# A change to a kernel

A Trainium2 kernel in Tile. Each change is traced through the code before it is run; then its result is given, and at the end why.

## The inputs

From the reference program:

~~~python
D_MODEL = 1024
BATCH = 1
SEQ = 256
DEPTH = 2
GRID_W = 64
N_EVEN = (DEPTH + 1) // 2
N_ODD = DEPTH // 2
D_FF = 4 * D_MODEL
NORM_EPS = 1e-6
SSD_HEAD_DIM = 64
SSD_WIDTH = D_MODEL
SSD_HEADS = SSD_WIDTH // SSD_HEAD_DIM
SSD_GROUPS = 2
SSD_STATE = 128
SSD_CONV = 5
SSD_CHUNK = 128
SSD_CONV_CH = SSD_WIDTH + 2 * SSD_GROUPS * SSD_STATE
NA_HEAD_DIM = 64
NA_WIDTH = D_MODEL
NA_HEADS = NA_WIDTH // NA_HEAD_DIM
NA_KH_MAX = 8
NA_KW = 16
AB_IN = SSD_WIDTH + SSD_CONV_CH + 2 * SSD_HEADS + 3 * NA_WIDTH
AB_MIX = SSD_WIDTH + NA_WIDTH
ML_HEADS = 8
ML_DV = 2 * D_MODEL // ML_HEADS
ML_DK = ML_DV // 2
ML_CHUNK = 128
ML_WIDTH = ML_HEADS * ML_DV
ML_QK = ML_HEADS * ML_DK
ML_IN = 2 * ML_QK + 2 * ML_WIDTH + 4 * ML_HEADS
kernel_name = "hybrid_ssd_natten_mlstm_encoder"
_first_inputs = setup_inputs
_narrow_inputs = setup_inputs
~~~

The reference program's inputs, by name, type and shape:

~~~text
x: float32 [1, 256, 1024]
c: float32 [1, 1024]
ada_w: float32 [2, 1024, 6144]
ada_b: float32 [2, 6144]
norm_g: float32 [2, 4, 1024]
mlp_w1: float32 [2, 1024, 4096]
mlp_w2: float32 [2, 4096, 1024]
ab_w_in: float32 [1, 1024, 5664]
ab_conv_w: float32 [1, 5, 1536]
ab_conv_b: float32 [1, 1536]
ab_dt_bias: float32 [1, 2, 16]
ab_a_log: float32 [1, 2, 16]
ab_d_skip: float32 [1, 16]
ab_ssd_norm: float32 [1, 1024]
ab_rpb: float32 [1, 16, 15, 31]
ab_w_out: float32 [1, 2048, 1024]
ml_w_in: float32 [1, 1024, 6176]
ml_gate_b: float32 [1, 4, 8]
ml_head_norm: float32 [1, 2048]
ml_w_out: float32 [1, 2048, 1024]
~~~

## The kernel

This version passes the check below. Parts that the changes do not touch are left out, as marked.

~~~python
from collections import defaultdict, deque
from contextlib import ExitStack
import numpy as np
import concourse.bass as bass
import concourse.tile as tile
from concourse import mybir
from concourse._compat import with_exitstack
F32 = mybir.dt.float32
F32R = mybir.dt.float32r
BF16 = mybir.dt.bfloat16
AF = mybir.ActivationFunctionType
ALU = mybir.AluOpType
AX = mybir.AxisListType
PSUM = bass.MemoryType.PSUM
P = 128
D = 1024
KT = D // P
NT = 2
SEQ = 256
EPS = 1e-6
NEG = -1.0e30
LOW = 1.0e-17
LN_LOW = float(np.log(LOW))
RAW_BUFS = 3
SPLIT_AHEAD = 2
SPLIT_BUFS = 3
START_PE = (4, 2, 2, 1, 0)
WARM = 3
SCRIPT = """S0 W0 e0 l1 V0 l2 f12 S1 p0 e1 S2 W1 q0 V1 S3 p1 W2 V2 e2 l1 S4 q1 S5 p2 W3 v3 e3 l2 S6 W4 p3 q2 q3 V4 w5 S7
p4 V5 p5 W6 e4 q4 v6 W7 V7 q5 p6 p7 q6 q7"""
START_ORDER = "awaaawwaawawawww"
RAW_TAGS = (0, 0, 1, 0, 0, 0, 1, 0)
MLP_FROM, MLP_TO = 2, 15
SUB_LEAD = 250
# ... lines 35 to 43 left out
LEADS = (125, 75, 50, 75)
class Trunk:
    def __init__(self, ctx, tc, io):
# ... lines 47 to 49 left out
        pool = lambda name, bufs, **kw: ctx.enter_context(tc.tile_pool(name=name, bufs=bufs, **kw))
        self.const = pool("const", 1)
# ... lines 52 to 54 left out
        self.big = pool("big", 1)
# ... lines 56 to 69 left out
    def bank(self):
        self.flip ^= 1
        if self.flip or self.only_sd:
            return self.sd.tile([P, 512], F32, name="sd")
        return self.yp.tile([P, 512], F32, name="yp")
    def abank(self):
        return self.acc.tile([P, 512], F32, name="acc")
    @staticmethod
    def step(q):
        while q:
            try:
                next(q[0])
                return
            except StopIteration:
                q.popleft()
    def adv(self, n):
        na, nb = n if isinstance(n, tuple) else (n, n)
        for i in range(max(na, nb)):
            if i < na:
                self.step(self.qa)
            if i < nb:
                self.step(self.qb)
    def drain(self):
        while self.qa or self.qb:
            self.adv(1)
    def drain_a(self):
        while self.qa:
            self.step(self.qa)
    def slab(self, ap, nh=2, hw=1024, bufs=None, ada=None, tag=None):
        self.slabs.append((ap, nh, hw, bufs, ada, tag, LEADS[self.stage]))
        self.count += 1 if ada else nh
    def event(self, fn, keys=(), side=0):
        self.events.append((fn, tuple(keys), side, self.count))
    def w(self, ap, fn, side=1, nh=2, hw=1024, bufs=None):
        n = len(self.slabs)
        base = self.count
        self.slab(ap, nh, hw, bufs)
        total = self.count
        for h in range(nh):
            self.count = base + h + 1
            self.event(lambda part, h=h: fn(h, *part[0]), [(n, h)], side)
        self.count = total
    def group(self, aps, bufs, fn):
        keys = []
        for ap, b in zip(aps, bufs):
            keys += [(len(self.slabs), 0), (len(self.slabs), 1)]
            self.slab(ap, bufs=b)
        self.event(fn, keys)
    def ada(self, ap, fn, tag=None):
        self.slab(ap, ada=fn, tag=tag)
    def call(self, fn):
        self.event(lambda parts: fn())
    def run(self):
# ... lines 123 to 126 left out
        def load():
            while queue:
# ... lines 129 to 133 left out
                if isinstance(tag, tuple):
                    raw = [self.tmp.tile([P, 1024], F32, name=v, bufs=b) for v, b in tag]
                    for h in range(nh):
                        nc.sync.dma_start(out=raw[h][:, :hw], in_=ap[:, h * hw:(h + 1) * hw])
                else:
                    raw = self.big.tile([P, 2048], F32, name=tag) if tag else self.rawp.tile([P, 2048], F32,
# ... lines 140 to 146 left out
        def prep(n, h, lead=None):
# ... lines 148 to 155 left out
            if bufs:
                if h == 0:
                    wide[n] = [self.big.tile([P, 2048], F32R, name=b) for b in bufs]
                wh, wl = (v[:, h * hw:(h + 1) * hw] for v in wide[n])
            else:
                wh = self.whp.tile([P, 1024], F32R, name="wh")[:, :hw]
                wl = self.wlp.tile([P, 1024], F32R, name="wl")[:, :hw]
            src = raw[h][:, :hw] if isinstance(raw, list) else raw[:, h * hw:(h + 1) * hw]
            with self.tc.high_priority(self.slabs[n][6] if lead is None else lead):
                cuts = 2 if n in self.wait else 1
                for c in range(cuts):
                    cs = slice(c * hw // cuts, (c + 1) * hw // cuts)
# ... lines 168 to 182 left out
    def mm_ws(self, out, wh, wl, xh, xl, nk=KT):
        mm = self.nc.tensor.matmul
        for k in range(nk):
            a, b = wh[:, k * P:(k + 1) * P], wl[:, k * P:(k + 1) * P]
            mm(out=out, lhsT=a, rhs=xh[:, k, :], start=(k == 0), stop=False)
            mm(out=out, lhsT=a, rhs=xl[:, k, :], start=False, stop=False)
            mm(out=out, lhsT=b, rhs=xh[:, k, :], start=False, stop=(k == nk - 1))
    def mm_as(self, outs, n0, wh, wl, xh, xl, first, last):
        mm = self.nc.tensor.matmul
        n = len(outs)
        trio = ((xh, wh), (xh, wl), (xl, wh))
        idx = [(i, j) for j in range(n) for i in range(3)] if last else [(i, j) for i in range(3) for j in range(n)]
        for i, j in idx:
            x, w = trio[i]
            mm(out=outs[j], lhsT=x, rhs=w[:, n0 + j * 512:n0 + (j + 1) * 512], start=first and i == 0,
               stop=last and i == 2)
    def setup(self):
        nc, io, const = self.nc, self.io, self.const
        def vec(name, shape, src):
            t = const.tile(shape, F32, name=name)
            self.late.append((t, src))
            return t
        self.late = []
        self.cT = vec("cT", [P, KT], io["c"])
        self.x = const.tile([P, NT, D], F32, name="x")
        xv = io["x"].rearrange("(t p) d -> p t d", p=P)
        for t in range(NT):
            self.late.append((self.x[:, t, :], xv[:, t, :]))
        self.ab_f = vec("ab_f", [P, KT, 2], io["ada_b_f"])
        self.ng_f = vec("ng_f", [P, KT], io["norm_g_f"])
# ... lines 213 to 220 left out
        th = const.tile([P, KT], F32, name="cth")
        nc.scalar.activation(out=th, in_=self.cT, func=AF.Tanh, scale=0.5)
        nc.vector.scalar_tensor_tensor(out=th, in0=th, scalar=1.0, in1=self.cT, op0=ALU.add, op1=ALU.mult)
        self.cond = const.tile([P, KT], F32, name="cond")
        nc.vector.tensor_scalar(out=self.cond, in0=th, scalar1=0.5, scalar2=None, op0=ALU.mult)
        ones = const.tile([P, P], F32, name="ones")
        nc.vector.memset(ones, 1.0)
        self.nhalf = const.tile([P, 2], F32, name="nhalf")
        nc.vector.memset(self.nhalf, -0.5)
        def mask(name, cm, pat, cmp):
            m = const.tile([P, P], F32, name=name)
            nc.gpsimd.affine_select(out=m, in_=ones, pattern=[[pat, P]], base=0, channel_multiplier=cm,
                                    compare_op=cmp, fill=0.0)
            return m
        self.ident = mask("ident", 1, -1, ALU.is_equal)
        self.m_le = mask("m_le", -1, 1, ALU.is_ge)
        self.m_ge = mask("m_ge", 1, -1, ALU.is_ge)
        self.m_gt = mask("m_gt", 1, -1, ALU.is_gt)
        self.m_lt = mask("m_lt", -1, 1, ALU.is_gt)
        self.ones = ones
        self.onesr = const.tile([P, P], F32R, name="onesr")
        nc.vector.tensor_copy(out=self.onesr, in_=ones)
        pick = const.tile([48, 16], F32, name="pick")
        nc.vector.memset(pick, 0.0)
        for r in (0, 32):
            nc.gpsimd.affine_select(out=pick[r:r + 16], in_=pick[r:r + 16], pattern=[[-1, 16]], base=0,
                                    channel_multiplier=1, compare_op=ALU.not_equal, fill=1.0)
        self.pick = const.tile([48, 16], F32R, name="pickr")
        nc.vector.tensor_copy(out=self.pick, in_=pick)
        self.identr = const.tile([P, P], F32R, name="identr")
        nc.vector.tensor_copy(out=self.identr, in_=self.ident)
        self.onezero = const.tile([P, 2], F32, name="onezero")
        nc.vector.memset(self.onezero[:, 0:1], 1.0)
        nc.vector.memset(self.onezero[:, 1:2], 0.0)
    def load_late(self):
        for t, src in self.late:
            self.nc.sync.dma_start(out=t, in_=src)
        self.late = []
    def setup_late(self):
        nc = self.nc
        self.load_late()
        nc.vector.tensor_scalar(out=self.convw, in0=self.convw, scalar1=0.5, scalar2=None, op0=ALU.mult)
        nc.vector.tensor_scalar(out=self.convb, in0=self.convb, scalar1=0.5, scalar2=None, op0=ALU.mult)
        nc.scalar.activation(out=self.nea, in_=self.nea, func=AF.Exp)
        nc.vector.tensor_scalar(out=self.nea, in0=self.nea, scalar1=-1.0, scalar2=None, op0=ALU.mult)
    def row_parts(self, hi_lo, rows, src):
        nc = self.nc
        nc.vector.tensor_copy(out=hi_lo[0:rows], in_=src)
        nc.vector.tensor_tensor(out=hi_lo[32:32 + rows], in0=src, in1=hi_lo[0:rows].bitcast(F32), op=ALU.subtract)
    def add_ada(self, layer, j, where):
        st = {}
        def slab(s):
            def fn(raw):
                nc = self.nc
                if s == 0:
                    acc = st["acc"] = self.tmp.tile([P, D], F32, name="ada", bufs=1)
                    nc.gpsimd.memset(acc, 0.0)
                    nc.scalar.dma_start(out=acc[0:1, :], in_=self.io["ada_b"][layer, j])
                    if j % 3:
                        st["g"] = self.tmp.tile([P, D], F32, name="bc", bufs=1)
# ... lines 281 to 290 left out
        for s in range(4):
            where.append((self.io["ada_w"][layer, j, s], slab(s)))
    def ada_end(self, layer, j, acc, g):
        nc = self.nc
        out = self.tmp.tile([P, D], F32, name=("shift", "scale", "gate")[j % 3], bufs=1)
        for q in range(2):
            sl = slice(q * 512, (q + 1) * 512)
            hi = self.tmp.tile([P, 512], F32R, name="uh", bufs=3)
            lo = self.tmp.tile([P, 512], F32R, name="ul", bufs=3)
            nc.scalar.copy(out=hi, in_=acc[:, sl])
            nc.vector.tensor_tensor(out=lo, in0=acc[:, sl], in1=hi.bitcast(F32), op=ALU.subtract)
            ps = self.bank()
            nc.tensor.matmul(out=ps, lhsT=self.onesr, rhs=hi, start=True, stop=False)
            nc.tensor.matmul(out=ps, lhsT=self.onesr, rhs=lo, start=False, stop=True)
            if j % 3 == 0:
                nc.scalar.copy(out=out[:, sl], in_=ps)
# ... lines 307 to 312 left out
    def spread(self, chunks):
        q = deque()
        for l, j in chunks:
            self.add_ada(l, j, q)
        def a(n=1):
            for _ in range(n):
                if q:
                    self.ada(*q.popleft())
        return a
    def squares(self, views):
        nc = self.nc
        ss = self.tmp.tile([P, 2], F32, name="ss", bufs=4)
        for i, v in enumerate(views):
            junk = self.tmp.tile([P, 512], BF16, name="junk", bufs=1)
            nc.scalar.activation(out=junk, in_=v, func=AF.Square, scale=1.0 / 32.0, accum_out=ss[:, i:i + 1])
        return ss
    def rstd_of(self, ss):
        nc = self.nc
        r = self.tmp.tile([P, 1], F32, name="rstd", bufs=4)
        self.sum_ins = nc.vector.tensor_scalar(out=r, in0=ss[:, 0:1], scalar1=ss[:, 1:2], scalar2=EPS, op0=ALU.add,
                                               op1=ALU.add)
        nc.gpsimd.tensor_tensor(out=r, in0=r, in1=self.nhalf[:, 0:1], op=ALU.pow)
        return r
    def sub_end(self, t, banks, out=None):
# ... lines 337 to 340 left out
        m = [self.tmp.tile([P, 512], F32, name="xn", bufs=4) for _ in hs]
# ... lines 342 to 360 left out
        if t == 0:
            self.hh = self.big.tile([P, KT, SEQ], F32R, name="hh")
            self.hl = self.big.tile([P, KT, SEQ], F32R, name="hl")
        for q in range(2):
# ... lines 365 to 371 left out
            self.split_t(ps.rearrange("p (k t) -> p k t", k=4), self.hh[dst], self.hl[dst])
    def split_t(self, src, hi, lo, scale=None):
        nc = self.nc
        if scale is None:
            nc.scalar.copy(out=hi, in_=src)
            nc.vector.tensor_tensor(out=lo, in0=src, in1=hi.bitcast(F32), op=ALU.subtract)
        else:
            nc.scalar.activation(out=hi, in_=src, func=AF.Copy, scale=scale)
            nc.vector.scalar_tensor_tensor(out=lo, in0=src, scalar=scale, in1=hi.bitcast(F32),
                                           op0=ALU.mult, op1=ALU.subtract)
    def log1p(self, e, shape):
        nc = self.nc
        z = self.tmp.tile(shape, F32, name="l1p_z", bufs=1)
        w = self.tmp.tile(shape, F32, name="l1p_w", bufs=1)
# ... lines 386 to 389 left out
        p = self.tmp.tile(shape, F32, name="l1p_p", bufs=1)
# ... lines 391 to 396 left out
    def start(self):
        nc, io = self.nc, self.io
        zero = self.tmp.tile([P, 512], F32R, name="uh", bufs=3)
        def begin():
            self.only_sd = True
            self.hh = self.big.tile([P, KT, SEQ], F32R, name="hh")
            self.hl = self.big.tile([P, KT, SEQ], F32R, name="hl")
            self.xn = self.big.tile([P, NT, D], F32, name="xt")
            for t in range(NT):
                xt = self.x[:, t, :]
                r = self.rstd_of(self.squares([xt[:, :512], xt[:, 512:]]))
                nc.scalar.activation(out=self.xn[:, t, :], in_=xt, func=AF.Copy, scale=r)
            self.xc = [self.big.tile([P, 6, 260], F32, name=n) for n in ("y", "nay")]
            for v in self.xc:
                nc.gpsimd.memset(v, 0.0)
            zf = self.tmp.tile([P, 512], F32, name="s2", bufs=3)
            nc.vector.memset(zf, 0.0)
            nc.vector.scalar_tensor_tensor(out=self.ab_f[:, :, 1], in0=self.ab_f[:, :, 1], scalar=1.0, in1=self.ng_f,
                                           op0=ALU.add, op1=ALU.mult)
            nc.vector.tensor_copy(out=zero, in_=zf)
            self.cbk = [self.abank() for _ in range(4)] + [self.yp.tile([P, 512], F32, name="yp") for _ in range(2)]
            for i in range(WARM):
                for b in self.cbk:
                    nc.tensor.matmul(out=b, lhsT=zero[:, :P], rhs=zero, start=(i == 0), stop=False)
        late = deque()
        def some(n=1):
            while n and late:
                late.popleft()()
                n -= 1
        def block(kt0, nb, on_pe):
# ... lines 427 to 429 left out
            def part(s):
                def fn(raw):
                    if s == 0:
                        st["acc"] = self.tmp.tile([P, 512], F32, name="nap")[:, :wd]
# ... lines 434 to 454 left out
            def end():
                acc, cols, bank = st["acc"], st["cols"], st["bank"]
                for j in range(2 * nb):
                    mm(out=cols[:, j:j + 1], lhsT=acc[:, j * P:(j + 1) * P], rhs=self.ones[:, 0:1], start=False,
                       stop=(j == 2 * nb - 1))
                for b in range(nb):
                    for t in range(NT):
                        c0 = (kt0 + b) * P
                        nc.tensor.transpose(out=bank[b][:, (t + 2) * P:(t + 3) * P], in_=self.xn[:, t, c0:c0 + P],
                                            identity=self.ident)
                late.append(h_of)
            def h_of():
                cols, bank = st["cols"], st["bank"]
                col = self.tmp.tile([P, 2, 2], F32, name="adcol")
# ... lines 469 to 474 left out
                for b in range(nb):
                    hf = self.tmp.tile([P, SEQ], F32, name="s2", bufs=3)
# ... lines 477 to 548 left out
        def mid():
            self.qa.extend(convs[1] + convs[0])
            self.only_sd = False
            self.xt = self.big.tile([P, NT, D], F32, name="xt")
            self.bT = self.big.tile([P, 2, SEQ], F32, name="bT")
            self.cTT = self.big.tile([P, 2, SEQ], F32, name="cTT")
            self.bt = self.big.tile([P, NT, 2, P], F32, name="bt")
        self.call(mid)
    def small_unit(self, name, side):
        nc = self.nc
        def fn(h, wh, wl):
            ps = self.abank()
            self.mm_ws(ps[:, :256], wh, wl, self.hh, self.hl)
            v = self.tmp.tile([32, SEQ], F32, name="s2", bufs=3)
            nc.scalar.copy(out=v, in_=ps[0:32, :256])
            ps = self.bank()
            for t in range(NT):
                nc.tensor.transpose(out=ps[:, t * 32:(t + 1) * 32], in_=v[:, t * P:(t + 1) * P],
                                    identity=self.ident[0:32, 0:32])
            g = side(ps[:, :64].rearrange("p (t n) -> p t n", t=NT))
            next(g)
            self.qa.appendleft(g)
        self.w(self.io[name], fn, 1, 1, 1024)
    def conv_side(self, pair):
        nc = self.nc
        outs = []
        for ct, xc in pair:
            if ct < 8:
                a = self.tmp.tile([P, SEQ], F32, name="cva")
# ... lines 578 to 584 left out
        for j in range(1, 5):
            for (ct, xc), a in zip(pair, outs):
                nc.vector.scalar_tensor_tensor(out=a, in0=xc[:, j:j + SEQ], scalar=self.convw[:, ct, j:j + 1], in1=a,
                                               op0=ALU.mult, op1=ALU.add)
        yield
        for (ct, xc), a in zip(pair, outs):
            th = self.tmp.tile([P, SEQ], F32, name="s2", bufs=3)
            nc.scalar.activation(out=th, in_=a, func=AF.Tanh)
            nc.vector.scalar_tensor_tensor(out=a, in0=th, scalar=1.0, in1=a, op0=ALU.add, op1=ALU.mult)
            if ct < 10:
                ps = self.bank()
                for t in range(NT):
                    nc.tensor.transpose(out=ps[:, t * P:(t + 1) * P], in_=a[:, t * P:(t + 1) * P],
                                        identity=self.ident)
                dst = self.xt[:, :, ct * P:(ct + 1) * P] if ct < 8 else self.bt[:, :, ct - 8, :]
                pv = ps[:, :SEQ].rearrange("p (t c) -> p t c", t=NT)
                nc.scalar.copy(out=dst, in_=pv)
        yield
    def dt_side(self, ps):
        nc = self.nc
        v = self.tmp.tile([P, NT, 32], F32, name="dtv", bufs=1)
        nc.vector.tensor_tensor(out=v, in0=ps, in1=self.dtb.unsqueeze(1).broadcast_to([P, NT, 32]), op=ALU.add)
        yield
        e = self.tmp.tile([P, NT, 32], F32, name="dte", bufs=1)
        nc.scalar.activation(out=e, in_=v, func=AF.Abs)
        nc.scalar.activation(out=e, in_=e, func=AF.Exp, scale=-1.0)
        l = self.log1p(e, [P, NT, 32])
        self.dt = self.big.tile([P, NT, 32], F32, name="dt")
        nc.vector.scalar_tensor_tensor(out=self.dt, in0=v, scalar=0.0, in1=l, op0=ALU.max, op1=ALU.add)
        low = self.tmp.tile([P, NT, 32], F32, name="l1p_z", bufs=1)
        nc.gpsimd.tensor_scalar(out=low, in0=v, scalar1=-LN_LOW, scalar2=0.0, op0=ALU.add, op1=ALU.min)
        adt = self.tmp.tile([P, NT, 32], F32, name="dtv", bufs=1)
        nc.vector.tensor_tensor(out=adt, in0=self.dt, in1=self.nea.unsqueeze(1).broadcast_to([P, NT, 32]),
                                op=ALU.mult)
        yield
        ps = self.bank()
        jobs = [(self.m_le, 0, 0), (self.m_le, 1, 0), (self.m_ge, 0, 1), (self.m_ge, 1, 1),
                (self.m_gt, 0, 0), (self.m_lt, 1, 1)]
        for i, (m, c, d) in enumerate(jobs):
            nc.tensor.matmul(out=ps[:, i * 16:(i + 1) * 16], lhsT=m, rhs=adt[:, c, d * 16:(d + 1) * 16],
                             start=True, stop=True)
        cs = self.tmp.tile([P, 4, 16], F32, name="dtc", bufs=1)
        nc.vector.tensor_copy(out=cs, in_=ps[:, :64])
        dec = self.big.tile([P, 6, 16], F32, name="dec")
        nc.scalar.activation(out=dec, in_=ps[:, :96], func=AF.Exp)
        self.cum = (dec[:, 1, :], dec[:, 2, :])
        for d in range(2):
# ... lines 632 to 634 left out
        v = self.tmp.tile([P, NT, 32], F32, name="dtv", bufs=1)
        nc.vector.tensor_scalar(out=v, in0=self.dt, scalar1=LOW, scalar2=None, op0=ALU.max)
        ln = self.tmp.tile([P, NT, 32], F32, name="l1p_p", bufs=1)
        nc.scalar.activation(out=ln, in_=v, func=AF.Ln)
        e = self.tmp.tile([P, NT, 32], F32, name="dte", bufs=1)
        nc.scalar.activation(out=e, in_=ln, func=AF.Exp, scale=-1.0)
        nc.vector.tensor_tensor(out=ln, in0=ln, in1=low, op=ALU.add)
        nc.vector.tensor_tensor(out=e, in0=e, in1=v, op=ALU.mult)
        nc.vector.scalar_tensor_tensor(out=ln, in0=e, scalar=-1.0, in1=ln, op0=ALU.add, op1=ALU.add)
        phi = self.big.tile([P, 4, 16], F32, name="cs")
        nc.vector.tensor_tensor(out=phi.rearrange("p (d c) h -> p d c h", d=2),
                                in0=ln.rearrange("p c (d h) -> p d c h", d=2),
                                in1=cs.rearrange("p (d c) h -> p d c h", d=2), op=ALU.subtract)
        yield
        zf = self.tmp.tile([48, 512], F32, name="s2", bufs=3)
        nc.vector.memset(zf, 0.0)
        rows = []
        for src, name in ((cs, "csr"), (phi, "phr")):
            ps = self.bank()
            for i in range(4):
                nc.tensor.transpose(out=ps[0:16, i * P:(i + 1) * P], in_=src[:, i, :], identity=self.ident)
            r = self.big.tile([48, 512], F32R, name=name)
            nc.vector.tensor_copy(out=r, in_=zf)
            self.row_parts(r, 16, ps[0:16, :])
            rows.append(r)
        self.csr, self.phr = rows
        yield
    def ssd_side(self):
        nc = self.nc
        b64 = lambda v: v.unsqueeze(2).broadcast_to([P, 8, 64])
        v3 = lambda v: v.rearrange("p (h d) -> p h d", d=64)
        self.y = self.big.tile([P, NT, D], F32, name="y")
        ps = self.bank()
        for c in range(NT):
            for g in range(2):
                i = 2 * g + c
                nc.tensor.matmul(out=ps[:, i * P:(i + 1) * P], lhsT=self.bT[:, g, c * P:(c + 1) * P],
                                 rhs=self.cTT[:, g, c * P:(c + 1) * P], start=True, stop=True)
        cb = self.big.tile([P, 4, P], F32, name="cb")
        nc.scalar.copy(out=cb, in_=ps)
        yield
        for g in range(2):
            gs = slice(g * 512, (g + 1) * 512)
            hs = slice(g * 8, (g + 1) * 8)
            for h in range(8):
                cs = slice(g * 512 + h * 64, g * 512 + (h + 1) * 64)
                nc.scalar.activation(out=self.y[:, :, cs], in_=self.xt[:, :, cs], func=AF.Copy,
                                     scale=self.dsk[:, g * 8 + h:g * 8 + h + 1])
                if h % 4 == 3:
                    yield
            for d in range(2):
                src, dst = d, 1 - d
                xw = self.tmp.tile([P, 512], F32, name="s2", bufs=3)
                nc.vector.tensor_tensor(out=v3(xw), in0=v3(self.xt[:, src, gs]), in1=b64(self.wst[d][:, hs]),
                                        op=ALU.mult)
                ps = self.bank()
                nc.tensor.matmul(out=ps, lhsT=self.bt[:, src, g, :], rhs=xw, start=True, stop=True)
                st = self.tmp.tile([P, 512], F32, name="s2", bufs=3)
                nc.scalar.copy(out=st, in_=ps)
                ps = self.bank()
                nc.tensor.matmul(out=ps, lhsT=self.cTT[:, g, dst * P:(dst + 1) * P], rhs=st, start=True, stop=True)
                yv = self.y[:, dst, gs]
                t = self.tmp.tile([P, 512], F32, name="s2", bufs=3)
                nc.vector.tensor_tensor(out=v3(t), in0=v3(ps), in1=b64(self.cum[d][:, hs]), op=ALU.mult)
                nc.vector.tensor_tensor(out=yv, in0=yv, in1=t, op=ALU.add)
                yield
        for hp in range(8):
            g = hp // 4
            e = self.tmp.tile([P, 2, NT, 2, P], F32, name="w4")
            for d in range(2):
                ps = self.bank()
                pv = ps.rearrange("p (c i t) -> p c i t", c=NT, i=2)
                nc.tensor.matmul(out=ps, lhsT=self.identr, rhs=self.far[d].unsqueeze(1).broadcast_to([P, 4, P]),
                                 start=True, stop=False)
                for i in range(2):
                    h = 2 * hp + i
                    nc.tensor.matmul(out=pv[:, :, i, :], lhsT=self.pick[:, h:h + 1].broadcast_to([48, P]),
                                     rhs=self.csr[:, d * 256:(d + 1) * 256].rearrange("p (c t) -> p c t", c=NT),
                                     start=False, stop=False)
                for c in range(NT):
                    i0 = (2 * d + c) * P
                    nc.tensor.matmul(out=pv[:, c], lhsT=self.phr[:, i0:i0 + P],
                                     rhs=self.pick[:, 2 * hp:2 * hp + 2].unsqueeze(2).broadcast_to([48, 2, P]),
                                     start=False, stop=(c == 1))
                nc.scalar.activation(out=e[:, d], in_=pv, func=AF.Exp)
                yield
            m = self.tmp.tile([P, NT, 2, P], F32, name="rm")
            nc.vector.tensor_tensor(out=m, in0=e[:, 0], in1=e[:, 1], op=ALU.add)
            nc.vector.tensor_tensor(out=m, in0=m, in1=cb[:, 2 * g:2 * g + 2, :].unsqueeze(2).broadcast_to([P, NT, 2, P]),
                                    op=ALU.mult)
            yield
            ps = self.bank()
            for c in range(NT):
                for i in range(2):
                    h = 2 * hp + i
                    nc.tensor.matmul(out=ps[:, c * P + i * 64:c * P + (i + 1) * 64], lhsT=m[:, c, i, :],
                                     rhs=self.xt[:, c, h * 64:(h + 1) * 64], start=True, stop=True)
            yv = self.y[:, :, hp * P:(hp + 1) * P]
            nc.vector.tensor_tensor(out=yv, in0=ps[:, :256].rearrange("p (c d) -> p c d", c=2), in1=yv, op=ALU.add)
            yield
    def na_qk_unit(self, j, which):
        nc = self.nc
        def fn(h, wh, wl):
            if h == 0:
                self.qkps = self.abank()
                if which == 0:
                    self.qk = self.tmp.tile([P, 2, 2, SEQ], F32, name="qk")
            ps = self.qkps[:, h * 256:(h + 1) * 256]
            self.mm_ws(ps, wh, wl, self.hh, self.hl)
            if which == 0:
                nc.scalar.activation(out=self.qk[:, 0, h, :].rearrange("p (f r w) -> p f r w", f=2, r=4),
                                     in_=ps.rearrange("p (r f w) -> p f r w", r=4, f=2), func=AF.Copy, scale=0.125)
            else:
                nc.scalar.copy(out=self.qk[:, 1, h, :], in_=ps)
                self.qb.append(self.na_side(2 * j + h, self.qk[:, :, h, :]))
        return fn
    def na_side(self, pair, qk):
        nc = self.nc
        pts = []
        for i in range(2):
            head = 2 * pair + i
            rows = slice(i * 64, (i + 1) * 64)
            ps = self.bank()
            for f in range(2):
                nc.tensor.matmul(out=ps[:, f * 160:(f + 1) * 160], lhsT=qk[rows, 0, f * P:(f + 1) * P],
                                 rhs=qk[rows, 1, :].rearrange("p (r w) -> p r w", w=64)[:, :, f * 24:f * 24 + 40],
                                 start=True, stop=True)
            bias = self.tmp.tile([P, 320], F32, name="rpb")
            nc.sync.dma_start(out=bias, in_=self.io["rpb"][head])
            s = self.tmp.tile([P, 320], F32, name="nas")
            mx = self.tmp.tile([P, 2], F32, name="namx")
            for f in range(2):
                fs = slice(f * 160, (f + 1) * 160)
                nc.vector.tensor_tensor_reduce(out=s[:, fs], in0=ps[:, fs], in1=bias[:, fs], op0=ALU.add,
                                               op1=ALU.min, scale=-1.0, scalar=3.0e38, accum_out=mx[:, f:f + 1])
            yield
            pad = self.npad[i]
            nsum = self.tmp.tile([P, 2], F32, name="nasum")
            win = [pad[:, f].rearrange("p (r w) -> p r w", w=64)[:, :, f * 24:f * 24 + 40] for f in range(2)]
            for f in range(2):
                nc.scalar.activation(out=win[f], in_=s[:, f * 160:(f + 1) * 160].rearrange("p (r w) -> p r w", w=40),
                                     func=AF.Exp, scale=-1.0, bias=mx[:, f:f + 1], accum_out=nsum[:, f:f + 1])
            nc.vector.reciprocal(out=nsum, in_=nsum)
            for f in range(2):
# ... lines 779 to 785 left out
            pt = self.tmp.tile([P, 512], F32, name="nap")
# ... lines 787 to 789 left out
        ps = self.bank()
# ... lines 791 to 795 left out
        if pair == 0:
            while len(self.qa) > 4:
                self.step(self.qa)
            self.nay = self.big.tile([P, KT, SEQ], F32, name="nay")
# ... lines 800 to 802 left out
    def rows_mm(self, ps, t, i, wh, wl):
        ts = slice(t * P, (t + 1) * P)
        for k in range(2):
            kt = 2 * i + k
            self.mm_as([ps], k * 512, wh, wl, self.hh[:, kt, ts], self.hl[:, kt, ts], kt == 0, kt == KT - 1)
    def rows_unit(self, half, banks, evac):
        def fn(h, wh, wl):
            if half == 0 and h == 0:
                banks.extend(self.abank() for _ in range(NT))
            for t in range(NT):
                self.rows_mm(banks[t], t, 2 * half + h, wh, wl)
            if half == 1 and h == 1:
                for t in range(NT):
                    evac(t, banks[t])
        return fn
# ... lines 818 to 840 left out
    def out_mm(self, t, k, wh, wl, xh, xl, first, last):
        ts = slice(t * P, (t + 1) * P)
        self.mm_as(self.ops[t], 0, wh, wl, xh[:, ts], xl[:, ts], first, last)
    def kslab_unit(self, s, get):
        def fn(h, wh, wl):
            if s == 0 and h == 0:
                self.ops = [[self.abank() for _ in range(2)] for _ in range(NT)]
            xh, xl = get(2 * s + h)
            for t in range(NT):
                self.out_mm(t, 2 * s + h, wh, wl, xh, xl, s == 0 and h == 0, False)
        return fn
    def kslab_tail(self, aps, bufs, s, get, out=None):
        def fn(parts):
            for t in range(NT):
                ts = slice(t * P, (t + 1) * P)
                for j in range(2):
                    for i, (wh, wl) in enumerate(parts):
                        xh, xl = get(2 * s + i)
                        self.mm_as([self.ops[t][j]], j * 512, wh, wl, xh[:, ts], xl[:, ts], False, i == 3)
                with self.tc.high_priority(SUB_LEAD):
                    self.sub_end(t, self.ops[t], out)
        self.group(aps, bufs, fn)
        self.wait.add(len(self.slabs) - 1)
    def pair_t(self, rows, scale=None):
        nc = self.nc
        ps = self.bank()
        for k in range(2):
            for t in range(NT):
                nc.tensor.transpose(out=ps[:, (k * 2 + t) * P:(k * 2 + t + 1) * P], in_=rows(k, t),
                                    identity=self.ident)
        hi = self.tmp.tile([P, 2, SEQ], F32R, name="uh", bufs=3)
        lo = self.tmp.tile([P, 2, SEQ], F32R, name="ul", bufs=3)
        if scale is None:
            self.split_t(ps.rearrange("p (k t) -> p k t", k=2), hi, lo)
        else:
            for k in range(2):
                self.split_t(ps[:, k * 256:(k + 1) * 256], hi[:, k, :], lo[:, k, :], scale=scale(k))
        return hi, lo
    def pair_f(self, src):
        hi = self.tmp.tile([P, 2, SEQ], F32R, name="uh", bufs=3)
        lo = self.tmp.tile([P, 2, SEQ], F32R, name="ul", bufs=3)
        self.split_t(src, hi, lo)
        return hi, lo
    def pairs_of(self, n, make):
        pairs = {}
        def prep(s):
            if s < n and s not in pairs:
                pairs[s] = make(s)
        def get(k):
            s = k // 2
            prep(s)
            if k % 2 == 0:
                prep(s + 1)
            return tuple(v[:, k % 2, :] for v in pairs[s])
        return get
    def mixer_tail(self, ws, get, bufs):
        self.call(lambda: get(2 * len(ws) - 4))
        self.kslab_tail(ws[-2:], [None, bufs], len(ws) - 2, get)
    def layer0(self):
# ... lines 900 to 903 left out
        def begin():
            self.v = self.big.tile([P, NT, D], F32, name="v")
            self.qa.append(self.ssd_side())
            self.far = []
            for d, m in ((0, self.m_gt), (1, self.m_lt)):
                f = self.big.tile([P, P], F32R, name=f"far{d}")
                nc.vector.tensor_scalar(out=f, in0=m, scalar1=NEG, scalar2=None, op0=ALU.mult)
                self.far.append(f)
            self.npad = [self.big.tile([P, 2, SEQ], F32, name=f"np{i}") for i in range(2)]
            for v in self.npad:
                nc.gpsimd.memset(v, 0.0)
        self.call(begin)
        zss, pairs = {}, {}
        def v_evac(g):
            def evac(t, ps):
                nc.scalar.copy(out=self.v[:, t, g * 512:(g + 1) * 512], in_=ps)
            return evac
        def z_evac(g):
            def evac(t, ps):
                sl = slice(g * 512, (g + 1) * 512)
                th = self.tmp.tile([P, 512], F32, name="s2", bufs=3)
                nc.scalar.activation(out=th, in_=ps, func=AF.Tanh, scale=0.5)
                nc.vector.scalar_tensor_tensor(out=th, in0=th, scalar=1.0, in1=ps, op0=ALU.add, op1=ALU.mult)
                yv = self.y[:, t, sl]
                nc.vector.scalar_tensor_tensor(out=yv, in0=yv, scalar=0.5, in1=th, op0=ALU.mult, op1=ALU.mult)
                if t not in zss:
                    zss[t] = self.tmp.tile([P, 2], F32, name="zss")
                junk = self.tmp.tile([P, 512], BF16, name="junk", bufs=1)
                nc.scalar.activation(out=junk, in_=yv, func=AF.Square, scale=1.0 / 32.0, accum_out=zss[t][:, g:g + 1])
            return evac
        def zside():
            for t in range(NT):
                r = self.rstd_of(zss[t])
                nc.vector.scalar_tensor_tensor(out=self.y[:, t, :], in0=self.y[:, t, :], scalar=r, in1=self.snorm,
                                               op0=ALU.mult, op1=ALU.mult)
                yield
        def after_z():
            self.drain()
            self.snorm = self.big.tile([P, D], F32, name="v")
            nc.scalar.dma_start(out=self.snorm, in_=io["ssd_norm"].partition_broadcast(P))
            self.qa.append(zside())
        def make(s):
            if s < 4:
                return self.pair_f(self.nay[:, 2 * s:2 * s + 2, :])
            return self.pair_t(lambda k, t: self.y[:, t, (2 * s - 8 + k) * P:(2 * s - 7 + k) * P])
# ... lines 949 to 951 left out
        for name, sa, sb, n_ada in PLAN0:
# ... lines 953 to 958 left out
            elif kind == "z":
# ... lines 960 to 962 left out
                if i == 3:
                    self.call(after_z)
            else:
                self.w(w_out[i], self.kslab_unit(i, get), steps)
            a(n_ada)
        self.mixer_tail(w_out, get, ("xt", "v"))
    def mlp(self, layer, ada_js, head_bufs, out=None):
        nc, io = self.nc, self.io
        us = {}
        def head_evac(t, ps):
            m = self.tmp.tile([P, 512], F32, name="rm")
# ... lines 974 to 978 left out
            for j in range(2):
                if t == 0:
                    us[j] = tuple(self.tmp.tile([P, 2, SEQ], F32R, name=n, bufs=3) for n in ("uh", "ul"))
# ... lines 982 to 986 left out
        def w1(j):
            def fn(h, wh, wl):
# ... lines 989 to 991 left out
                if h == 1:
                    m = self.tmp.tile([P, 512], F32, name="rm")
                    nc.scalar.activation(out=m, in_=self.ups, func=AF.Relu)
                    uh = self.tmp.tile([P, 2, SEQ], F32R, name="uh", bufs=3)
                    ul = self.tmp.tile([P, 2, SEQ], F32R, name="ul", bufs=3)
# ... lines 997 to 1002 left out
        def get(k):
            return tuple(v[:, k % 2, :] for v in us[k // 2])
# ... lines 1005 to 1013 left out
    def gates_side(self, ps):
        nc = self.nc
        gt = self.big.tile([P, NT, 32], F32, name="gt")
# ... lines 1017 to 1021 left out
        e = self.tmp.tile(shape, F32, name="dte", bufs=1)
# ... lines 1023 to 1025 left out
        lf = self.tmp.tile(shape, F32, name="dtv", bufs=1)
# ... lines 1027 to 1029 left out
        ps = self.bank()
# ... lines 1031 to 1038 left out
        gb = self.tmp.tile([P, 2, NT, 8], F32, name="dtc", bufs=1)
        nc.vector.tensor_copy(out=gb, in_=ps[:, :32].rearrange("p (d t h) -> p d t h", d=2, t=2))
        ga = self.big.tile([P, 2, NT, 8], F32, name="dt")
        self.nga = self.big.tile([P, 2, NT, 8], F32, name="cs")
# ... lines 1043 to 1046 left out
        ps = self.bank()
        ar = self.big.tile([8, 2, SEQ], F32, name="np0")
# ... lines 1049 to 1053 left out
        m = self.big.tile([8, 2, SEQ], F32, name="np1")
        zf = self.tmp.tile([48, 512], F32, name="s2", bufs=3)
        nc.vector.memset(zf, 0.0)
        self.mrow = self.big.tile([48, 512], F32R, name="csr")
# ... lines 1058 to 1065 left out
        self.thr = self.big.tile([P, 2, NT, 8], F32, name="dec")
        ps = self.bank()
# ... lines 1068 to 1076 left out
    SPAN = {(0, 0): (0, 0, 256), (0, 1): (256, 128, 128), (1, 0): (0, 0, 128), (1, 1): (128, 0, 256)}
    def ml_scores(self, h):
# ... lines 1079 to 1087 left out
        e = self.tmp.tile([P, 2, 384], F32, name="w4")
# ... lines 1089 to 1101 left out
        tiles = [self.tmp.tile([P, 384], F32R, name=n, bufs=b) for n, b in names]
# ... lines 1103 to 1106 left out
    def ml_head(self, h, eh, el):
# ... lines 1108 to 1111 left out
        hd = self.big.tile([P, NT, SEQ], F32, name=f"np{h % 2}")
        ss = self.tmp.tile([P, NT], F32, name="mlss")
        for t in range(NT):
# ... lines 1115 to 1125 left out
            den = self.tmp.tile([P, 2], F32, name="mlden")
# ... lines 1127 to 1136 left out
            junk = self.tmp.tile([P, 512], BF16, name="junk", bufs=1)
# ... lines 1138 to 1147 left out
    def ml_side(self):
        s = {}
        for h in range(2):
            s[h] = self.ml_scores(h)
            yield
        for h in range(8):
            while h // 2 not in self.vparts:
                yield
            yield from self.ml_head(h, *s.pop(h))
            if h + 2 < 8:
                s[h + 2] = self.ml_scores(h + 2)
                yield
    def layer1(self, head_bufs):
# ... lines 1161 to 1163 left out
        def v_evac(g):
            def evac(t, ps):
                if t == 0:
                    self.vh = self.tmp.tile([P, NT, 2, 258], F32R, name="qk")
                    tags = (("bT", "cTT"), ("bt", "cb"))[g % 2]
                    self.vl = [self.big.tile([P, NT, 258], F32R, name=n) for n in tags]
# ... lines 1170 to 1181 left out
        def o_evac(g):
            def evac(t, ps):
                while self.heads_done < 2 * g + 2:
                    self.step(self.qb)
                th = self.tmp.tile([P, 512], F32, name="s2", bufs=3)
                nc.scalar.activation(out=th, in_=ps, func=AF.Tanh, scale=0.5)
                dst = self.so[t][:, g * 512:(g + 1) * 512]
                nc.vector.scalar_tensor_tensor(out=dst, in0=th, scalar=1.0, in1=dst, op0=ALU.add, op1=ALU.mult)
            return evac
# ... lines 1191 to 1193 left out
        def begin():
            self.qT = self.big.tile([P, KT, SEQ], F32, name="xt")
            self.kT = self.big.tile([P, KT, SEQ], F32, name="y")
        self.call(begin)
        def qk_unit(which, j):
            def fn(h, wh, wl):
                if h == 0:
                    self.qkps = self.abank()
                ps = self.qkps[:, h * 256:(h + 1) * 256]
                self.mm_ws(ps, wh, wl, self.hh, self.hl)
                dst = (self.qT, self.kT)[which][:, 2 * j + h, :]
                nc.scalar.activation(out=dst, in_=ps, func=AF.Copy, scale=128.0 ** -0.5 if which == 0 else 1.0)
            return fn
        def chain():
            self.drain()
            self.so = [self.big.tile([P, 2 * D], F32, name=n) for n in ("v", "nay")]
            self.qb.append(self.ml_side())
# ... lines 1211 to 1229 left out
    def build(self):
        self.setup()
        self.layer0()
        self.stage = 1
        self.mlp(0, [(0, 5), (1, 0), (1, 1)], ("nay", "y"))
        self.stage = 2
        self.layer1(("v", "nay"))
        self.stage = 3
        self.mlp(1, [(1, 5)], ("v", "nay"), self.io["out"])
        self.run()
@with_exitstack
def trunk_kernel(ctx: ExitStack, tc: tile.TileContext, **io):
    Trunk(ctx, tc, io).build()
def _ws(w):
    n = w.shape[1]
    return np.ascontiguousarray(
        w.reshape(8, 128, n // 256, 2, 128).transpose(2, 1, 3, 0, 4)).reshape(n // 256, 128, 2048)
def _single(w):
    return np.ascontiguousarray(w.reshape(8, 128, 128).transpose(1, 0, 2)).reshape(128, 1024)
def _rows(w):
    n = w.shape[1]
    return np.ascontiguousarray(
        w.reshape(2, 4, 128, n // 512, 512).transpose(3, 0, 2, 1, 4)).reshape(n // 512, 2, 128, 2048)
def _ks(w):
    k = w.shape[0]
    return np.ascontiguousarray(w.reshape(k // 256, 2, 128, 1024).transpose(0, 2, 1, 3)).reshape(k // 256, 128, 2048)
def _fm(v):
    v = np.asarray(v)
    return np.ascontiguousarray(np.moveaxis(v.reshape(v.shape[:-1] + (v.shape[-1] // 128, 128)), -1, 0))
# ... lines 1259 to 1273 left out
def _padded(w):
    return np.concatenate([w, np.zeros((w.shape[0], 128 - w.shape[1]), w.dtype)], axis=1)
# ... lines 1276 to 1317 left out
def kernel(**inputs):
# ... lines 1319 to 1323 left out
    for name, a in arrays.items():
        feeds[f"in_{name}"] = a
        aps[name] = nc.dram_tensor(f"in_{name}", a.shape, mybir.dt.from_np(a.dtype), kind="ExternalInput").ap()
    aps["out"] = nc.dram_tensor("out_0", (SEQ, D), F32, kind="ExternalOutput").ap()
# ... lines 1328 to 1332 left out
~~~

## The check

Each version is built for the chip and then run in the instruction-level simulator with its race detector on. The run must end, and the outputs must be finite and agree with the reference within bounds. A version can fail by a data race, a semaphore race, a deadlock, NaN or inf, wrong values, a read of memory that it has not written, or a refusal by the build. The simulator fills memory that was never written with NaN and refuses most reads of bytes that still belong to an earlier tile. Tile gives a tile its slot at its first write; tiles of one tag take their slots in the order in which the code first writes them, while other ready work may be reordered; a deadlock over slots is found when the kernel is built.

## Change 1, to the kernel above

~~~diff
--- before.py
+++ after.py
@@ -247,8 +247,6 @@
                                     channel_multiplier=1, compare_op=ALU.not_equal, fill=1.0)
         self.pick = const.tile([48, 16], F32R, name="pickr")
         nc.vector.tensor_copy(out=self.pick, in_=pick)
-        self.identr = const.tile([P, P], F32R, name="identr")
-        nc.vector.tensor_copy(out=self.identr, in_=self.ident)
         self.onezero = const.tile([P, 2], F32, name="onezero")
         nc.vector.memset(self.onezero[:, 0:1], 1.0)
         nc.vector.memset(self.onezero[:, 1:2], 0.0)
@@ -641,23 +639,19 @@
         nc.vector.tensor_tensor(out=ln, in0=ln, in1=low, op=ALU.add)
         nc.vector.tensor_tensor(out=e, in0=e, in1=v, op=ALU.mult)
         nc.vector.scalar_tensor_tensor(out=ln, in0=e, scalar=-1.0, in1=ln, op0=ALU.add, op1=ALU.add)
-        phi = self.big.tile([P, 4, 16], F32, name="cs")
+        phi = self.phi = self.big.tile([P, 4, 16], F32, name="cs")
         nc.vector.tensor_tensor(out=phi.rearrange("p (d c) h -> p d c h", d=2),
                                 in0=ln.rearrange("p c (d h) -> p d c h", d=2),
                                 in1=cs.rearrange("p (d c) h -> p d c h", d=2), op=ALU.subtract)
         yield
         zf = self.tmp.tile([48, 512], F32, name="s2", bufs=3)
         nc.vector.memset(zf, 0.0)
-        rows = []
-        for src, name in ((cs, "csr"), (phi, "phr")):
-            ps = self.bank()
-            for i in range(4):
-                nc.tensor.transpose(out=ps[0:16, i * P:(i + 1) * P], in_=src[:, i, :], identity=self.ident)
-            r = self.big.tile([48, 512], F32R, name=name)
-            nc.vector.tensor_copy(out=r, in_=zf)
-            self.row_parts(r, 16, ps[0:16, :])
-            rows.append(r)
-        self.csr, self.phr = rows
+        ps = self.bank()
+        for i in range(4):
+            nc.tensor.transpose(out=ps[0:16, i * P:(i + 1) * P], in_=cs[:, i, :], identity=self.ident)
+        self.csr = self.big.tile([48, 512], F32R, name="csr")
+        nc.vector.tensor_copy(out=self.csr, in_=zf)
+        self.row_parts(self.csr, 16, ps[0:16, :])
         yield
     def ssd_side(self):
         nc = self.nc
@@ -701,23 +695,20 @@
         for hp in range(8):
             g = hp // 4
             e = self.tmp.tile([P, 2, NT, 2, P], F32, name="w4")
+            for i in range(2):
+                h = 2 * hp + i
+                ps = self.bank()
+                nc.tensor.matmul(out=ps, lhsT=self.pick[:, h:h + 1].broadcast_to([48, P]), rhs=self.csr, start=True,
+                                 stop=True)
+                for dc in range(4):
+                    nc.scalar.activation(out=e[:, dc // 2, dc % 2, i, :], in_=ps[:, dc * P:(dc + 1) * P], func=AF.Exp,
+                                         bias=self.phi[:, dc, h:h + 1])
+                yield
             for d in range(2):
-                ps = self.bank()
-                pv = ps.rearrange("p (c i t) -> p c i t", c=NT, i=2)
-                nc.tensor.matmul(out=ps, lhsT=self.identr, rhs=self.far[d].unsqueeze(1).broadcast_to([P, 4, P]),
-                                 start=True, stop=False)
-                for i in range(2):
-                    h = 2 * hp + i
-                    nc.tensor.matmul(out=pv[:, :, i, :], lhsT=self.pick[:, h:h + 1].broadcast_to([48, P]),
-                                     rhs=self.csr[:, d * 256:(d + 1) * 256].rearrange("p (c t) -> p c t", c=NT),
-                                     start=False, stop=False)
-                for c in range(NT):
-                    i0 = (2 * d + c) * P
-                    nc.tensor.matmul(out=pv[:, c], lhsT=self.phr[:, i0:i0 + P],
-                                     rhs=self.pick[:, 2 * hp:2 * hp + 2].unsqueeze(2).broadcast_to([48, 2, P]),
-                                     start=False, stop=(c == 1))
-                nc.scalar.activation(out=e[:, d], in_=pv, func=AF.Exp)
-                yield
+                cm = -1 if d == 0 else 1
+                blk = e[:, d].rearrange("p c i t -> p (c i) t")
+                nc.gpsimd.affine_select(out=blk, in_=blk, pattern=[[0, 4], [-cm, P]], base=0, channel_multiplier=cm,
+                                        compare_op=ALU.is_ge, fill=0.0)
             m = self.tmp.tile([P, NT, 2, P], F32, name="rm")
             nc.vector.tensor_tensor(out=m, in0=e[:, 0], in1=e[:, 1], op=ALU.add)
             nc.vector.tensor_tensor(out=m, in0=m, in1=cb[:, 2 * g:2 * g + 2, :].unsqueeze(2).broadcast_to([P, NT, 2, P]),
@@ -904,11 +895,6 @@
         def begin():
             self.v = self.big.tile([P, NT, D], F32, name="v")
             self.qa.append(self.ssd_side())
-            self.far = []
-            for d, m in ((0, self.m_gt), (1, self.m_lt)):
-                f = self.big.tile([P, P], F32R, name=f"far{d}")
-                nc.vector.tensor_scalar(out=f, in0=m, scalar1=NEG, scalar2=None, op0=ALU.mult)
-                self.far.append(f)
             self.npad = [self.big.tile([P, 2, SEQ], F32, name=f"np{i}") for i in range(2)]
             for v in self.npad:
                 nc.gpsimd.memset(v, 0.0)
~~~

### Trace

**Step 1. Hunks in order.**
- `setup`: removes `identr`, a [128,128] F32R tile in `const`, and its vector copy.
- `dt_side`: keeps `phi` (tag `cs`, [P,4,16]) as `self.phi`. Removes the transposes of `phi` and the tile `phr`, so one `bank()` call goes. `csr` is built alone.
- `ssd_side`: for each `hp`, two matmuls (one per head i) each fill a 512-column bank from `csr`. Eight Exp activations carry `bias=self.phi[:, dc, h:h + 1]`. Two `gpsimd.affine_select` calls work in place on `e`. The `identr`, `far` and `phr` matmuls go.
- `begin` in `layer0`: removes `far0` and `far1`.

**Step 2. Are removed names still read?** The printed readers of `self.identr`, `self.far` and `self.phr` are the removed lines in `ssd_side`. Parts of `ml_scores`, `gates_side` and `layer1` are left out, and no reader there can be shown or assumed. The tags `far0`, `far1` and `phr` have no other printed user. Removing them only frees space.

**Step 3. Does csr have all its bytes?** `nc.vector.tensor_copy(out=self.csr, in_=zf)` writes 48 rows by 512. `row_parts(self.csr, 16, ...)` then writes rows 0..15 with the high part and rows 32..47 with the low part. Rows 16..31 keep zero from `zf`. The transposes fill `ps[0:16, 0:512]` with i = 0..3, each from cs [128,16] to [16,128]. All bytes read are written.

**Step 4. The new matmul.** `lhsT=self.pick[:, h:h + 1].broadcast_to([48, P])` is K=48, M=128, and `rhs=self.csr` is 48 x 512. The output is 512 fp32 = 2048 bytes, exactly one bank. Both operands are F32R in SBUF. `pick` is zero except at (r+h, h) for r = 0 and 32, so each output row is high + low of head h. For hp=0, h is 0,1; for hp=4, 8,9; for hp=7, 14,15. All lie inside 16 columns. `start=True, stop=True` clears the bank's bits and overwrites it, so no stale accumulation is used.

**Step 5. Do the indices agree?** `jobs` orders the sums as (d0,c0), (d0,c1), (d1,c0), (d1,c1), so cs index i = 2d+c. `phi` is arranged with `"p (d c) h"`, the same order. The activation reads `ps[:, dc*P:(dc+1)*P]`, adds `phi[:, dc, h]` and writes `e[:, dc // 2, dc % 2, i, :]`. At dc=0 this is d0,c0; at dc=2, d1,c0; at dc=3, d1,c1. The removed code took `phr` columns from (2d+c)*P and `csr` columns from d*256 + c*128. These are the same numbers. Partition is s and column is t in both forms, because `phr` was the stationary operand.

**Step 6. Is the bias legal?** ScalarE accepts a [128,1] per-partition pointer operand. `phi[:, dc, h:h+1]` is a fp32 [P,1] slice in SBUF. The input is in PSUM and the output in SBUF. One fp32 fused add applies before Exp, so the high/low split of phi is not needed for accuracy.

**Step 7. Lifetime of phi.** `phi` was last read in `dt_side`; now its last read is at hp=7. The next printed tile of tag `cs` in `big` (bufs 1) is `self.nga` in `gates_side`. `after_z` calls `self.drain()` in layer 0, which exhausts `qa` including `ssd_side`, before layer 1 emits `gates_side`. Thus no later tile is first written ahead of those readers in code order, and Tile's release depends on all accessors. The local `cs` in `dt_side` is tag `dtc`, a different tag, and its last read is still within `dt_side`. Is `self.phi` set before its first read? `begin` appends `ssd_side` to `qa`, while `small_unit` puts the `dt_side` generator at the left, and `ssd_side` needs `self.wst` and `self.csr` from the same generator. Left-out lines hold parts of the script, but `phi` is set before `csr` in that generator, so the earlier dependence covers it.

**Step 8. Masks.** For d=0, cm=-1: the condition is -p + t >= 0, keeping t >= s. The old `far[0]` came from `m_gt`, 1 where p - t > 0, the exact complement. For d=1, cm=1: p - t >= 0 is kept, and `m_lt` marked t - p > 0. The diagonal stays in both. The view `"p c i t -> p (c i) t"` is [P,4,128] with pattern counts 4 and 128; step 0 over the four blocks repeats the mask. `e[:, d]` is contiguous, so merging (c i) has one step of 128.

**Step 9. Engine and ordering.** GpSimd touches only `e` in SBUF, never PSUM. Each select reads and writes the same elements, so core k stays in its own partitions. ScalarE writes `e`, GpSimd rewrites it, and VectorE reads it in `m`. These are tracked accesses of one tile, and Tile supplies the cross-engine waits. All eight activations cover 2x2x2x128 = 1024 elements before the selects.

**Step 10. Banks and deadlock.** Each hp used 2+1 `bank()` calls; it still does. `dt_side` drops one, which shifts the `flip` parity. Each `ps` is consumed by instructions emitted before its generator yields, so neither pool gains a long-held bank. Yields per hp remain four. No slot cycle appears. The removed `phr` block carried only waits for its own bank and tile.

**Step 11. Exp before the mask.** Formerly masked positions had -1e30 added and gave 0. Now Exp sees cs_t - cs_s + ln dt_s for t < s in d=0, where cs falls with t, so the difference cs_t - cs_s is positive and the argument can be too. Above about 88.7 fp32 overflows. Over 127 steps this needs an average |adt| near 0.7, less the ln term. Does inf spread? `affine_select` with `fill=0.0` replaces the masked elements by selection, not by a product, before `m` reads them, so an inf would not reach `y`. Whether an inf occurs at all depends on `nea` and `dtb`, whose draws are not printed. This stays a risk, since inf on the way counts as a failure.

**Step 12. Weighing.** Indices, masks, lifetimes and operand rules close on printed lines. The riskiest new access is the unmasked Exp into `e`; `compare_op=ALU.is_ge, fill=0.0` removes its masked values before any sum. The remaining danger is a transient inf being caught, then an unseen reader of a removed name. The forecast is a pass, with moderate confidence.

Verdict before the run: it passes the check (chance of passing: 62 in 100).

### Result

The version produced NaN or inf.

~~~text
NonfiniteError: dt.float32@yp_1582_set+256:[[512, 128], [1, 128]]_acted has 1869 nonfinite elements, 11.407470703125%
~~~

## Trying a fix

Step 11 found this. Offset 256 in bank yp_1582 is `dc` = 2, so d = 1, c = 0, where t > s grows instead; 1869 of 128 x 128 Exp results are nonfinite. The mask must precede Exp, whose bias can stay.

~~~diff
--- before.py
+++ after.py
@@ -701,7 +701,6 @@
                 nc.tensor.matmul(out=ps, lhsT=self.pick[:, h:h + 1].broadcast_to([48, P]), rhs=self.csr, start=True,
                                  stop=True)
-                for dc in range(4):
-                    nc.scalar.activation(out=e[:, dc // 2, dc % 2, i, :], in_=ps[:, dc * P:(dc + 1) * P], func=AF.Exp,
-                                         bias=self.phi[:, dc, h:h + 1])
+                nc.vector.tensor_copy(out=e.rearrange("p d c i t -> p (d c) i t")[:, :, i, :],
+                                      in_=ps.rearrange("p (k t) -> p k t", k=4))
                 yield
             for d in range(2):
@@ -709,5 +708,10 @@
                 blk = e[:, d].rearrange("p c i t -> p (c i) t")
                 nc.gpsimd.affine_select(out=blk, in_=blk, pattern=[[0, 4], [-cm, P]], base=0, channel_multiplier=cm,
-                                        compare_op=ALU.is_ge, fill=0.0)
+                                        compare_op=ALU.is_ge, fill=NEG)
+                for c in range(NT):
+                    for i in range(2):
+                        h = 2 * hp + i
+                        ev = e[:, d, c, i, :]
+                        nc.scalar.activation(out=ev, in_=ev, func=AF.Exp, bias=self.phi[:, 2 * d + c, h:h + 1])
             m = self.tmp.tile([P, NT, 2, P], F32, name="rm")
             nc.vector.tensor_tensor(out=m, in0=e[:, 0], in1=e[:, 1], op=ALU.add)
~~~

Masked elements now enter Exp as `NEG` plus a finite bias and give 0, as in the original; kept ones have a cumulative difference of at most zero plus ln dt, so they stay finite. No tile, bank or yield is added. The copy fills all 1024 columns of `e` before the selects. New risks are the copy's merged view and the four-block select, which the stopped run may not have reached. Both index maps agree with the bias, so a pass is likely. Chance of passing: 88 in 100.

The patched version passed the check.

The pass confirms that masking before Exp removes the nonfinite results, and that the merged copy view, four-block select and later Exps work together; it was not run on a chip. It cures the fault and keeps the bias and select. It gives up Exp straight from PSUM: each Exp now waits for both heads' copies and its select. "The mask must precede Exp" is too strong: capping the argument before Exp, with the select kept after it, should also do (not run).

## Why change 1 failed

The check lists NaN or inf as a failure without limiting it to the outputs, and the message shows that it stops at an intermediate Exp result. Before the change, `self.far` was added in PSUM ahead of the Exp, so masked arguments stayed far below overflow. On a chip the later `fill=0.0` would likely have discarded each inf before `m` read `e`, so likely only the checker objects (not run).

The trace in hindsight. Step 11 found the mechanism but left it as a risk. Step 12 still named a transient inf as the remaining danger, yet forecast a pass, leaning on `compare_op=ALU.is_ge, fill=0.0`. That line protects `m`, not the Exp before it. Step 11 worked out only d=0, while the message fell on d=1, and left open whether the decay is large enough to overflow.

The new code put no bound in place of the removed -1e30. With nothing printed to bound `nea` or `dt`, a forecast of 62 for a pass was not supported.

The index, mask, bank and yield counts of steps 4, 5, 8 and 10 hold on recount. The second worry, an unseen reader of a removed name, did not materialise: the patched version passes without `identr`, `phr` and `far`.

To carry over. When a mask moves from before an Exp to after it, show for each direction that the Exp argument on the masked side cannot overflow, or cap or mask it before the Exp. A later select does not satisfy a check that rejects inf in intermediate results.
